# A change to a kernel

A Trainium2 kernel in Tile for eight cores. Each change is traced through the code before it is run; then its result is given, and at the end why.

## The inputs

From the reference program:

~~~python
D_MODEL = 1024
BATCH = 1
SEQ = 1024
DEPTH = 2
D_MIX = D_MODEL
CONV_WIDTH = D_MIX // 4
CONV_GROUPS = 4
CONV_K = 31
MLA_HEADS = 8
MLA_NOPE = 64
MLA_ROPE = 32
MLA_QK = MLA_NOPE + MLA_ROPE
MLA_V = 64
MLA_WIDTH = MLA_HEADS * MLA_V
Q_LORA = 768
KV_LORA = 256
ROPE_THETA = 10000.0
Q_BLOCK = 128
SG_WIDTH = D_MIX - CONV_WIDTH - MLA_WIDTH
SG_HEADS = 4
SG_HEAD_DIM = SG_WIDTH // SG_HEADS
SG_CHUNK = 128
IN_SIZES = (CONV_WIDTH, CONV_WIDTH, CONV_WIDTH,
            Q_LORA, KV_LORA, MLA_ROPE, MLA_WIDTH,
            SG_WIDTH, SG_WIDTH, SG_WIDTH)
IN_COLS = 3 * CONV_WIDTH + Q_LORA + KV_LORA + MLA_ROPE + MLA_WIDTH + 3 * SG_WIDTH
EPS = 1e-6
kernel_name = 'hybrid_conv_mla_sgu_parallel_heads'
_drawn_inputs = setup_float32
def setup_float32(seed: int = 0) -> dict:
    key = jax.random.key(0)
    ks = jax.random.split(key, 24)
    f32 = jnp.float32
    def nrm(k, shape, scale):
        return jax.random.normal(k, shape, f32) * scale
    def gain(k, shape):
        return 1.0 + 0.02 * jax.random.normal(k, shape, f32)
    L = DEPTH
    return {
        'x': jax.random.normal(ks[0], (BATCH, SEQ, D_MODEL), f32),
        'norm_g': gain(ks[1], (L, D_MODEL)),
        'w_in': nrm(ks[2], (L, D_MODEL, IN_COLS), D_MODEL ** -0.5),
        'conv_w': nrm(ks[3], (L, CONV_K, CONV_WIDTH), CONV_K ** -0.5),
        'conv_b': nrm(ks[4], (L, CONV_WIDTH), 0.01),
        'conv_ln_g': gain(ks[5], (L, CONV_WIDTH)),
        'conv_ln_b': nrm(ks[6], (L, CONV_WIDTH), 0.01),
        'conv_pw_w': nrm(ks[7], (L, CONV_WIDTH, CONV_WIDTH), CONV_WIDTH ** -0.5),
        'conv_pw_b': nrm(ks[8], (L, CONV_WIDTH), 0.01),
        'q_norm_g': gain(ks[9], (L, Q_LORA)),
        'w_uq': nrm(ks[10], (L, Q_LORA, MLA_HEADS * MLA_QK), Q_LORA ** -0.5),
        'kv_norm_g': gain(ks[11], (L, KV_LORA)),
        'w_ukv': nrm(ks[12], (L, KV_LORA, MLA_HEADS * (MLA_NOPE + MLA_V)), KV_LORA ** -0.5),
        'qk_q_g': gain(ks[13], (L, MLA_QK)),
        'qk_k_g': gain(ks[14], (L, MLA_QK)),
        'sg_ln_g': gain(ks[15], (L, SG_WIDTH)),
        'sg_ln_b': nrm(ks[16], (L, SG_WIDTH), 0.01),
        'sg_w': nrm(ks[17], (L, SG_HEADS, SG_CHUNK, SG_CHUNK), SG_CHUNK ** -0.5),
        'sg_b': 1.0 + nrm(ks[18], (L, SG_HEADS, SG_CHUNK), 0.1),
        'branch_norm_g': gain(ks[19], (L, D_MIX)),
        'w_out': nrm(ks[20], (L, D_MIX, D_MODEL), D_MIX ** -0.5),
    }
def setup_float32(seed=0):
    import zlib
    import numpy as np
    out = dict(_drawn_inputs(seed))
    spreads = {}
    factors = {'conv_b': 5.094,
     'conv_ln_g': 4.318,
     'conv_ln_b': 8.0,
     'conv_pw_b': 5.572,
     'q_norm_g': 4.163,
     'qk_q_g': 4.172,
     'qk_k_g': 4.588,
     'sg_ln_g': 8.0,
     'sg_ln_b': 27.406,
     'branch_norm_g': 2.699}
    for name, (base, spread) in spreads.items():
        noise = np.random.default_rng([zlib.crc32(name.encode()), seed]).standard_normal(out[name].shape)
        drawn = base * np.exp(spread * noise) if base else spread * noise
        out[name] = __import__('jax').numpy.asarray(drawn.astype(out[name].dtype))
    for name, factor in factors.items():
        out[name] = (out[name] * factor).astype(out[name].dtype)
    return out
def setup_inputs():
    return {k: jnp.asarray(v).astype(jnp.bfloat16) for k, v in setup_float32(0).items()}
~~~

## The kernel

This version passes the check below.

~~~python
import math
import numpy as np
import ml_dtypes
from concourse import mybir
import concourse.bass as bass
from concourse.replica_groups import get_dma_mask_from_physical, logical_to_physical_core_id
from concourse.libnrt import PhysicalAddress
BF = mybir.dt.bfloat16
HF = mybir.dt.float16
F32 = mybir.dt.float32
AF = mybir.ActivationFunctionType
ALU = mybir.AluOpType
AX = mybir.AxisListType
GROUPS = [list(range(8))]
EPS = 1e-6
H = 8
T = 128
NEG = -1.0e30
def input_shard_spec():
    return {"x": (None, ("core_a", "core_b", "hbm"), None)}
def _tables():
    half = 16
    inv = (10000.0 ** (-np.arange(half, dtype=np.float32) / half)).astype(np.float32)
    ang = np.arange(1024, dtype=np.float32)[:, None] * inv[None, :]
    cs = np.concatenate([np.cos(ang), np.sin(ang)], axis=1).astype(np.float32)
    ident = np.eye(128, dtype=np.float32)
    i = np.arange(128)
    mq = np.where(i[None, :] <= i[:, None], 0.0, NEG)
    mk = np.where(i[:, None] <= i[None, :], 0.0, NEG)
    tri = (i[:, None] <= i[None, :]).astype(np.float32)
    cb = np.concatenate([ident, mq, mk, tri], axis=1).astype(ml_dtypes.bfloat16)
    blk = np.zeros((4, 256), np.float32)
    for g in range(4):
        blk[g, g * 64:(g + 1) * 64] = 1.0
    return cs, cb, blk.astype(ml_dtypes.bfloat16)
class Clock:
    def __init__(self):
        self.reset()
    def reset(self):
        self.free, self.cur, self.eng = {"P": 0.0, "V": 0.0, "A": 0.0}, 0.0, None
    def use(self, eng, cost):
        hop = 0.0 if self.eng in (None, "P") and eng == "P" else (0.1 if eng == self.eng else 0.2)
        self.cur = max(self.free[eng], self.cur + hop) + cost
        self.free[eng], self.eng = self.cur, eng
class Timed:
    def __init__(self, eng, key, clock):
        self._e, self._k, self._c = eng, key, clock
    def __getattr__(self, name):
        f = getattr(self._e, name)
        if name in ("dma_start", "preload_act_table_set", "partition_id"):
            return f
        def call(*a, **k):
            r = f(*a, **k)
            o = k.get("out", a[0] if a else None)
            if name in ("tensor_reduce", "bn_stats"):
                o = k.get("in_", a[1] if len(a) > 1 else o)
            n = 1
            for d in o.shape[1:]:
                n *= d
            self._c.use(self._k, {"P": 0.02 + 0.00045 * n, "V": 0.08 + 0.00104 * n, "A": 0.09 + 0.00083 * n}[self._k])
            return r
        return call
class Plan:
    def __init__(self, clock):
        self.c, self.ev, self.jobs = clock, {}, []
    def start(self, lane, bonus=0.0, first=0.0):
        j = [list(lane), None, None, None, first, bonus]
        self.jobs.append(j)
        self._next(j)
    def mark(self, name, delay=0.0):
        self.ev[name] = self.c.cur + delay
    def _next(self, j):
        while True:
            if j[1] is None:
                if not j[0]:
                    self.jobs.remove(j)
                    return
                j[3], j[1] = j[0].pop(0)
            try:
                d = next(j[1])
                j[2] = (d,) if isinstance(d, str) else d
                return
            except StopIteration:
                self.ev[j[3]] = self.c.cur
                j[1] = None
    def run(self, until=None):
        while self.jobs and (until is None or until not in self.ev):
            best = None
            for j in self.jobs:
                eng, deps = j[2][0], j[2][1:]
                if any(d not in self.ev for d in deps):
                    continue
                rdy = max([j[4]] + [self.ev[d] for d in deps]) + 0.2
                t = max(self.c.free[eng], rdy)
                key = t - j[5]
                if best is None or key < best[0]:
                    best = (key, j, rdy)
            _, j, rdy = best
            self.c.cur, self.c.eng = rdy, None
            self._next(j)
            j[4] = self.c.cur
def kernel(tc, ins, outs):
    nc = tc.nc
    plan_clock = Clock()
    V, S, G, PE = Timed(nc.vector, "V", plan_clock), Timed(nc.scalar, "A", plan_clock), nc.gpsimd, Timed(nc.tensor, "P", plan_clock)
    cs_np, cb_np, blk_np = _tables()
    cs_d = nc.inline_tensor(cs_np, name="rope_cs")
    cb_d = nc.inline_tensor(cb_np, name="const_bf")
    blk_d = nc.inline_tensor(blk_np, name="const_blk")
    pid_sp = nc.sync.partition_id()
    pid_v = nc.vector.partition_id()
    import contextlib
    with contextlib.ExitStack() as es:
        cp = es.enter_context(tc.sbuf_pool(name="const", bufs=1))
        wp = es.enter_context(tc.sbuf_pool(name="wts", bufs=1))
        ap = es.enter_context(tc.sbuf_pool(name="act", bufs=1))
        sp = es.enter_context(tc.sbuf_pool(name="small", bufs=2))
        pp = es.enter_context(tc.psum_pool(name="ps", bufs=1))
        _n = [0]
        def ps(tag, shape=(128, 512), dt=F32):
            _n[0] += 1
            return pp.tile(list(shape), dt, tag=tag, bufs=1 if tag == "PV" else 2, name=f"{tag}{_n[0]}")
        def fl(lane, shape=(128, 512), dt=F32):
            _n[0] += 1
            return pp.tile(list(shape), dt, tag=f"fl{lane}" if lane < 2 else "tp", bufs=1, name=f"fl{_n[0]}")
        def tp(shape=(128, 1024), dt=HF):
            _n[0] += 1
            return pp.tile(list(shape), dt, tag="tp", bufs=1, name=f"tp{_n[0]}")
        def sm(n=1, dt=F32):
            _n[0] += 1
            return sp.tile([128, n], dt, bufs=1, name=f"sm{_n[0]}")
        x_sb = ap.tile([128, 1024], BF, tag="xbf", name="x_in")
        nc.sync.dma_start(out=x_sb[:], in_=ins["x"][0])
        cb = cp.tile([128, 512], BF, name="cb")
        nc.scalar.dma_start(out=cb[:], in_=cb_d[:, :])
        ident, mq, mk, tri = (cb[:, i * 128:(i + 1) * 128] for i in range(4))
        cs = cp.tile([128, 32], F32, name="cs")
        blk = cp.tile([4, 256], BF, name="blk")
        last, gate = [], [None]
        DATA = mybir.DependencyInfo(mybir.DependencyClass.Sync, mybir.DependencyReason.DATA)
        def wload(out, in_):
            d = nc.sync.dma_start(out=out, in_=in_)
            if len(last) >= 3:
                tc.add_manual_dep(d.ins, last[-3].ins.name, DATA, reason="throttle")
            if gate[0] is not None:
                tc.add_manual_dep(d.ins, gate[0].ins.name, DATA, reason="gate")
                gate[0] = None
            last.append(d)
        w_in = ins["w_in"]
        def win(l, name, c0, n, split=1):
            t = wp.tile([128, 8, n], BF, tag=name, name=f"{name}_{l}")
            ks = 8 // split
            for s in range(split):
                wload(t[:, s * ks:(s + 1) * ks, :],
                      w_in[l, s * ks * 128:(s + 1) * ks * 128, c0:c0 + n].rearrange("(k p) n -> p k n", p=128))
            return t
        W = [{}, {}]
        def load(l, *names):
            w = W[l]
            for nm in names:
                if nm == "kv":
                    w["kv"] = win(l, "wkv", 1536, 288)
                elif nm.startswith("cq"):
                    w[nm] = win(l, "w" + nm, 768 + 256 * int(nm[2]), 256)
                elif nm == "ukv":
                    w["ukv"] = wp.tile([128, 2, 1024], BF, tag="wukv", name=f"wukv_{l}")
                    wload(w["ukv"][:], ins["w_ukv"][l].rearrange("(k p) n -> p k n", p=128))
                elif nm == "uq":
                    w["uq"] = wp.tile([128, 6, 768], BF, tag="wuq", name=f"wuq_{l}")
                    for s in range(2):
                        wload(w["uq"][:, :, 384 * s:384 * s + 384],
                              ins["w_uq"][l, :, 384 * s:384 * s + 384].rearrange("(k p) n -> p k n", p=128))
                elif nm == "pw":
                    w["pw"] = wp.tile([128, 2, 256], BF, tag="wpw", name=f"wpw_{l}")
                    wload(w["pw"][:], ins["conv_pw_w"][l].rearrange("(k p) n -> p k n", p=128))
                elif nm == "out":
                    w["out"] = wp.tile([128, 8, 1024], BF, tag="wout", name=f"wout_{l}")
                    for k0, k1 in ((0, 2), (6, 8), (2, 4), (4, 6)):
                        wload(w["out"][:, k0:k1], ins["w_out"][l, k0 * 128:k1 * 128].rearrange("(k p) n -> p k n", p=128))
                else:
                    c0, n, sp_ = {"aag": (0, 512, 2), "uv": (2336, 512, 2), "zc": (512, 256, 1), "zs": (2848, 256, 1),
                                  "zm": (1824, 512, 2)}[nm]
                    w[nm] = win(l, "w" + nm, c0, n, sp_)
        def rows(nm):
            return ins[nm].rearrange("l (a b) -> (l a) b", b=128)
        Ra = cp.tile([32, 128], BF, name="Ra")
        nc.scalar.dma_start(out=Ra[0:16], in_=rows("norm_g"))
        nc.scalar.dma_start(out=Ra[16:28], in_=rows("q_norm_g"))
        nc.scalar.dma_start(out=Ra[28:32], in_=rows("kv_norm_g"))
        Rc = cp.tile([124, 128], BF, name="Rc")
        nc.gpsimd.dma_start(out=Rc[:], in_=ins["conv_w"].rearrange("l k (c b) -> (l k c) b", b=128))
        load(0, "kv")
        nc.sync.dma_start(out=cs[:], in_=cs_d[bass.ds(pid_sp * 128, 128), :])
        Rb = cp.tile([28, 128], BF, name="Rb")
        V.memset(Rb[:], 0.0)
        gq = nc.gpsimd
        gq.dma_start(out=Rb[24:26, 0:96], in_=ins["qk_q_g"][:, :])
        gq.dma_start(out=Rb[26:28, 0:96], in_=ins["qk_k_g"][:, :])
        gq.dma_start(out=Rb[0:16], in_=rows("branch_norm_g"))
        gq.dma_start(out=Rb[16:20], in_=rows("conv_ln_g"))
        gq.dma_start(out=Rb[20:24], in_=rows("conv_ln_b"))
        gb = cp.tile([128, 2, 2, 32], BF, name="gb")
        for j, nm in enumerate(("qk_q_g", "qk_k_g")):
            gq.dma_start(out=gb[:, j], in_=ins[nm][:, 64:96].unsqueeze(0).to_broadcast([128, 2, 32]))
        load(0, "cq0", "cq1", "ukv", "cq2", "uq", "aag")
        sgw = cp.tile([128, 8, 128], BF, name="sgw")
        nc.sync.dma_start(out=sgw[:], in_=ins["sg_w"].rearrange("l g t s -> t (l g) s"))
        nc.sync.dma_start(out=blk[:], in_=blk_d[:, :])
        sgb = cp.tile([4, 2, 128], BF, name="sgb")
        nc.sync.dma_start(out=sgb[:], in_=ins["sg_b"].rearrange("l g t -> g l t"))
        sgl = cp.tile([128, 2, 2, 256], BF, name="sgl")
        for j, nm in enumerate(("sg_ln_g", "sg_ln_b")):
            nc.sync.dma_start(out=sgl[:, j], in_=ins[nm][:, :].unsqueeze(0).to_broadcast([128, 2, 256]))
        cbias = cp.tile([1, 2, 2, 256], BF, name="cbias")
        for j, nm in enumerate(("conv_b", "conv_pw_b")):
            nc.sync.dma_start(out=cbias[:, j], in_=ins[nm][:, :].unsqueeze(0))
        S.preload_act_table_set("natural_log_exp_and_others")
        idh = cp.tile([128, 128], HF, name="idh")
        V.tensor_copy(idh[:], ident)
        eps = cp.tile([128, 1], F32, name="eps")
        V.memset(eps[:], EPS)
        ones = cp.tile([128, 128], BF, name="ones")
        V.memset(ones[:], 1.0)
        SC = 96.0 ** -0.5
        gla = cp.tile([128, 32], F32, name="gla")
        glb = cp.tile([128, 28], F32, name="glb")
        glc = cp.tile([128, 124], F32, name="glc")
        rt = [cp.tile([128, 4, 32], F32, name=f"rt{l}") for l in range(2)]
        rtb = [cp.tile([128, 2, 32], HF, name=f"rtb{l}") for l in range(2)]
        qsc = [cp.tile([128, 1], F32, name=f"qsc{l}") for l in range(2)]
        gbc = [cp.tile([128, 16, 128], HF, name=f"gbc{l}") for l in range(2)]
        wT = cp.tile([128, 8, 128], BF, name="wT")
        diags = [wp.tile([128, 2, 32, 128], BF, tag=f"diag{l}", name=f"diag{l}") for l in range(2)]
        def prep_a():
            gt = fl(0, (128, 1024), BF)
            PE.transpose(gt[:, 0:32], Ra[:, :], ident[0:32, 0:32])
            V.tensor_copy(gla[:], gt[:, 0:32])
        def prep_b():
            gt = fl(0, (128, 1024), BF)
            PE.transpose(gt[:, 0:28], Rb[:, :], ident[0:28, 0:28])
            V.tensor_copy(glb[:], gt[:, 0:28])
            for l in range(2):
                V.memset(qsc[l][:], SC)
                V.scalar_tensor_tensor(out=qsc[l][0:64], in0=glb[0:64, 24 + l:25 + l], scalar=SC,
                                       in1=glb[0:64, 26 + l:27 + l], op0=ALU.mult, op1=ALU.mult)
        def prep_r(l):
            c_, s_ = cs[:, 0:16], cs[:, 16:32]
            r = []
            for j in range(2):
                g1, g2 = gb[:, j, l, 0:16], gb[:, j, l, 16:32]
                r.append(G.tensor_tensor(out=rt[l][:, 2 * j, 0:16], in0=g1, in1=c_, op=ALU.mult))
                r.append(G.tensor_tensor(out=rt[l][:, 2 * j, 16:32], in0=g2, in1=c_, op=ALU.mult))
                r.append(G.tensor_tensor(out=rt[l][:, 2 * j + 1, 0:16], in0=g2, in1=s_, op=ALU.mult))
                r.append(G.tensor_scalar(out=rt[l][:, 2 * j + 1, 0:16], in0=rt[l][:, 2 * j + 1, 0:16], scalar1=-1.0,
                                         scalar2=None, op0=ALU.mult))
                r.append(G.tensor_tensor(out=rt[l][:, 2 * j + 1, 16:32], in0=g1, in1=s_, op=ALU.mult))
            r.append(G.tensor_copy(out=rtb[l][:], in_=rt[l][:, 0:2, :]))
            return r
        def bc_in(l, part):
            src = gla[:, 8 * l:8 * l + 8] if part == 0 else glb[:, 8 * l:8 * l + 8]
            return G.tensor_copy(out=gbc[l][:, 8 * part:8 * part + 8], in_=src.unsqueeze(2).to_broadcast([128, 8, 128]))
        def prep_c():
            gt = fl(0, (128, 1024), BF)
            PE.transpose(gt[:, 0:124], Rc[:, :], ident[0:124, 0:124])
            V.tensor_copy(glc[:], gt[:, 0:124])
        def prep_w(lane):
            wt = fl(lane, (128, 8, 128), BF)
            for h in range(8):
                PE.transpose(wt[:, h, :], sgw[:, h, :], ident)
            V.tensor_tensor(out=wT[:], in0=wt[:], in1=tri.unsqueeze(1).to_broadcast([128, 8, 128]), op=ALU.mult)
        def diag_tt(l, c, k0, k1, eng):
            sc = glc[:, 62 * l:62 * l + 62].rearrange("p (k c) -> p c k", c=2)[:, c, k0:k1]
            return eng.tensor_tensor(out=diags[l][:, c, k0:k1, :], in0=ident.unsqueeze(1).to_broadcast([128, k1 - k0, 128]),
                              in1=sc.unsqueeze(2).to_broadcast([128, k1 - k0, 128]), op=ALU.mult)
        def rs(in_, n, scale, outs_):
            L = sm(n)
            S.activation(L[:], in_, AF.Ln, bias=eps[:], scale=scale)
            res = []
            for m, b in outs_:
                o = sm(n)
                if b is None:
                    S.activation(o[:], L[:], AF.Exp, scale=m)
                else:
                    S.activation(o[:], L[:], AF.Exp, scale=m, bias=b)
                res.append(o)
            return L, res
        def sigm(in_, n, scale, lane):
            _n[0] += 1
            e = ap.tile([128, n], F32, tag=f"sg{n}_{lane}", name=f"sg{_n[0]}")
            yield "A"
            S.activation(e[:], in_, AF.Exp, scale=scale)
            yield "A"
            S.activation(e[:], e[:], AF.Ln, bias=1.0)
            yield "A"
            S.activation(e[:], e[:], AF.Exp, scale=-1.0)
            return e
        kvsrc = ap.tile([128, 8, 192], HF, name="kvsrc")
        qsrc = ap.tile([128, 8, 128], HF, name="qsrc")
        V.memset(qsrc[96:128], 0.0)
        V.memset(kvsrc[96:128, :, 0:128], 0.0)
        V.memset(kvsrc[96:97, :, 0:128], 1.0)
        def spin(n):
            d = ps("S", (128, 512))
            for _ in range(n):
                PE.matmul(d[:, 0:128], ones[:], ones[:], start=True, stop=True)
        def a2a(dst, src, stream, pat="R p S f -> S p R f", rep=False):
            with tc.collective(replica_groups=GROUPS, shared_outs=[dst], sems=1, stream=stream) as cc:
                (recv,) = cc.sems
                kw = {"repeat": pat} if rep else {"rearrange": pat}
                inc = cc.remote_dma_broadcast_einops(dst, src, remote_sem=recv, **kw)
                cc.wait_inc(recv, inc, acquire=[dst])
                return cc.last_trigger
        ORD = mybir.DependencyInfo(mybir.DependencyClass.NoSync, mybir.DependencyReason.DATA)
        def pool_after(insts, trig):
            for x in insts:
                tc.add_manual_dep(x.ins, trig.ins.name, ORD, reason="pool order")
        pool_jobs = []
        class St:
            pass
        def tok_bc(ap_, n, m):
            return ap_.unsqueeze(2).to_broadcast([128, n, m])
        def layer(l, x_cur, lanes):
            w = W[l]
            z = St()
            plan = Plan(plan_clock)
            hT = ap.tile([128, 8, 128], HF, tag="hT", name=f"hT{l}")
            junk = ap.tile([128, 1024], BF, tag="junk", name=f"junk{l}")
            z.yT = ap.tile([128, 8, 128], HF, tag="yT", name=f"yT{l}")
            z.xp = ap.tile([128, 1024], F32, tag="xp", name=f"xp{l}")
            rstd, rstd2, nhL, nrstd = sm(), sm(), sm(), sm()
            def proj(p, nm, c0=0, step=2):
                for k in range(8):
                    if k % step == 0:
                        yield ("P", "w:" + nm)
                    n = w[nm].shape[2]
                    PE.matmul(p[:, c0:c0 + n], hT[:, k, :], w[nm][:, k, :], start=(k == 0), stop=(k == 7))
            def f_aag(i):
                pa = fl(i)
                yield from proj(pa, "aag")
                sa = yield from sigm(pa[:, 256:512], 256, nrstd[:], i)
                yield "V"
                u = ap.tile([128, 256], HF, tag="u", name=f"u{l}")
                V.scalar_tensor_tensor(out=u[:], in0=pa[:, 0:256], scalar=rstd[:], in1=sa[:], op0=ALU.mult, op1=ALU.mult)
                yield "P"
                put = fl(i, (128, 8, 128), HF)
                for c in range(2):
                    PE.transpose(put[:, c, :], u[:, c * 128:(c + 1) * 128], idh)
                yield "V"
                z.ub = ap.tile([128, 2, 160], HF, tag="ub", name=f"ub{l}")
                V.tensor_copy(z.ub[:, :, 30:158], put[:, 0:2, :])
                hs = ap.tile([128, 2, 32], HF, tag="hs", name=f"hs{l}")
                G.memset(hs[:], 0.0)
                G.tensor_copy(out=hs[:, :, 0:30], in_=z.ub[:, :, 128:158])
                z.hd = ap.tile([128, 9, 64], HF, tag="hd", name=f"hd{l}")
                G.memset(z.hd[:, 0, :], 0.0)
                z.htrig = a2a(z.hd[:, 1:9, :], hs[:].rearrange("p a b -> p (a b)"), f"h{l}", pat="R p f -> S p R f", rep=True)
                plan.mark("halo", 2.8)
                if l == 0:
                    a = [bc_in(0, 1)]
                    a += [bc_in(1, 1), bc_in(1, 0)] + prep_r(1)
                    for c in range(2):
                        for k in range(0, 31, 4):
                            a.append(diag_tt(1, c, k, min(k + 4, 31), G))
                    pool_after(a, z.htrig)
            def f_uv(i):
                puv = fl(i)
                yield from proj(puv, "uv")
                yield "A"
                gsq = ap.tile([128, 512], F32, tag="gsq", name=f"gsq{l}")
                S.activation(gsq[:], puv[:], AF.Square, scale=rstd[:])
                yield "V"
                V.tensor_scalar(out=gsq[:], in0=gsq[:], scalar1=2 * 0.7978845608 * 0.044715, scalar2=2 * 0.7978845608,
                                op0=ALU.mult, op1=ALU.add)
                yield "V"
                V.scalar_tensor_tensor(out=gsq[:], in0=puv[:], scalar=rstd[:], in1=gsq[:], op0=ALU.mult, op1=ALU.mult)
                sg = yield from sigm(gsq[:], 512, -1.0, i)
                yield "V"
                z.gu = ap.tile([128, 512], F32, tag="gu", name=f"gu{l}")
                V.scalar_tensor_tensor(out=z.gu[:, 256:512], in0=puv[:, 256:512], scalar=rstd[:], in1=sg[:, 256:512],
                                       op0=ALU.mult, op1=ALU.mult)
                yield "V"
                bn, mv = sm(6), sm(2)
                V.bn_stats(bn[:], z.gu[:, 256:512])
                yield "V"
                V.bn_aggr(mv[:], bn[:])
                yield "A"
                L_ = sm()
                S.activation(L_[:], mv[:, 1:2], AF.Ln, bias=eps[:])
                yield "A"
                rsg = sm()
                S.activation(rsg[:], L_[:], AF.Exp, scale=-0.5)
                yield "V"
                V.scalar_tensor_tensor(out=z.gu[:, 0:256], in0=puv[:, 0:256], scalar=rstd[:], in1=sg[:, 0:256],
                                       op0=ALU.mult, op1=ALU.mult)
                yield "V"
                z.vn = ap.tile([128, 256], HF, tag="vn", name=f"vn{l}")
                V.tensor_scalar(out=z.vn[:], in0=z.gu[:, 256:512], scalar1=mv[:, 0:1], scalar2=rsg[:],
                                op0=ALU.subtract, op1=ALU.mult)
                yield "V"
                V.tensor_tensor(out=z.vn[:], in0=z.vn[:], in1=sgl[:, 0, l], op=ALU.mult)
                yield "V"
                V.tensor_tensor(out=z.vn[:], in0=z.vn[:], in1=sgl[:, 1, l], op=ALU.add)
            def f_zz(i):
                pz = fl(i)
                yield from proj(pz, "zc", 0, 4)
                yield from proj(pz, "zs", 256, 4)
                sz = yield from sigm(pz[:], 512, nrstd[:], i)
                yield "V"
                z.gz = ap.tile([128, 512], HF, tag="gz", name=f"gz{l}")
                V.scalar_tensor_tensor(out=z.gz[:], in0=pz[:], scalar=rstd[:], in1=sz[:], op0=ALU.mult, op1=ALU.mult)
            def f_zm(i):
                pzm = fl(i)
                yield from proj(pzm, "zm")
                szm = yield from sigm(pzm[:], 512, nrstd[:], i)
                yield "V"
                z.gm = ap.tile([128, 512], HF, tag="gm", name=f"gm{l}")
                V.scalar_tensor_tensor(out=z.gm[:], in0=pzm[:], scalar=rstd[:], in1=szm[:], op0=ALU.mult, op1=ALU.mult)
            def norm_rows(y, n, j0, tag):
                yield "A"
                ss, L_, r_ = sm(), sm(), sm()
                S.activation(junk[:, j0:j0 + n], y[:], AF.Square, accum_out=ss[:])
                yield "A"
                S.activation(L_[:], ss[:], AF.Ln, bias=eps[:], scale=1.0 / n)
                yield "A"
                S.activation(r_[:], L_[:], AF.Exp, scale=-0.5)
                yield "V"
                yn = ap.tile([128, n], HF, tag=tag, name=f"{tag}{l}")
                V.tensor_scalar(out=yn[:], in0=y[:], scalar1=r_[:], scalar2=None, op0=ALU.mult)
                return yn
            def f_mix(i):
                yield ("V", "uv", "zz")
                V.tensor_tensor(out=z.gu[:, 0:256], in0=z.gu[:, 0:256], in1=z.gz[:, 256:512], op=ALU.mult)
                yield ("P", "wT")
                pmx = fl(i)
                PE.matmul(pmx[:, 0:256], sgb[:, l, :], blk[:, :], start=True, stop=False)
                for h in range(4):
                    PE.matmul(pmx[:, h * 64:(h + 1) * 64], wT[:, 4 * l + h, :], z.vn[:, h * 64:(h + 1) * 64], start=False, stop=(h == 3))
                yield "V"
                ys = ap.tile([128, 256], F32, tag="ys", name=f"ys{l}")
                V.tensor_tensor(out=ys[:], in0=z.gu[:, 0:256], in1=pmx[:, 0:256], op=ALU.mult)
                ysn = yield from norm_rows(ys, 256, 0, "ysn")
                yield "P"
                pys = fl(i, (128, 8, 128), HF)
                for c in range(2):
                    PE.transpose(pys[:, c, :], ysn[:, c * 128:(c + 1) * 128], idh)
                yield "V"
                V.tensor_tensor(out=z.yT[:, 6:8], in0=pys[:, 0:2], in1=gbc[l][:, 14:16], op=ALU.mult)
            def f_conv(i):
                yield ("V", "halo")
                V.tensor_copy(z.ub[:, :, 0:30],
                              z.hd[:, bass.ds(pid_v, 1), :].rearrange("p o (a b) -> p (o a) b", a=2)[:, :, 0:30])
                dg = diags[l]
                pcv = fl(i)
                for c in range(2):
                    o = pcv[:, c * 128:(c + 1) * 128]
                    for k in range(31):
                        if k % 8 == 0:
                            yield "P"
                        PE.matmul(o, z.ub[:, c, k:k + 128], dg[:, c, k, :], start=(k == 0), stop=False)
                    PE.matmul(o, ones[0:1, :], cbias[:, 0, l, c * 128:(c + 1) * 128], start=False, stop=True)
                bn2, mv2 = sm(6), sm(2)
                yield "V"
                V.bn_stats(bn2[:], pcv[:, 0:256])
                yield "V"
                V.bn_aggr(mv2[:], bn2[:])
                yield "A"
                L_, rcl = sm(), sm()
                S.activation(L_[:], mv2[:, 1:2], AF.Ln, bias=eps[:])
                yield "A"
                S.activation(rcl[:], L_[:], AF.Exp, scale=-0.5)
                yield "V"
                cn = ap.tile([128, 256], HF, tag="cn", name=f"cn{l}")
                V.tensor_scalar(out=cn[:], in0=pcv[:, 0:256], scalar1=mv2[:, 0:1], scalar2=rcl[:],
                                op0=ALU.subtract, op1=ALU.mult)
                yield "P"
                pct = fl(i, (128, 8, 128), HF)
                for c in range(2):
                    PE.transpose(pct[:, c, :], cn[:, c * 128:(c + 1) * 128], idh)
                yield "V"
                cl = ap.tile([128, 2, 128], F32, tag="cl", name=f"cl{l}")
                for c in range(2):
                    V.tensor_scalar(out=cl[:, c, :], in0=pct[:, c, :], scalar1=glb[:, 16 + 2 * l + c:17 + 2 * l + c],
                                    scalar2=glb[:, 20 + 2 * l + c:21 + 2 * l + c], op0=ALU.mult, op1=ALU.add)
                clf = cl[:].rearrange("p a b -> p (a b)")
                scl = yield from sigm(clf, 256, -1.0, i)
                yield "V"
                csl = ap.tile([128, 2, 128], HF, tag="csl", name=f"csl{l}")
                V.tensor_tensor(out=csl[:].rearrange("p a b -> p (a b)"), in0=clf, in1=scl[:], op=ALU.mult)
                yield ("P", "w:pw")
                ppw = fl(i)
                for c in range(2):
                    PE.matmul(ppw[:, 0:256], csl[:, c, :], w["pw"][:, c, :], start=(c == 0), stop=False)
                PE.matmul(ppw[:, 0:256], ones[0:1, :], cbias[:, 1, l, :], start=False, stop=True)
                yield ("V", "zz")
                yc = ap.tile([128, 256], F32, tag="yc", name=f"yc{l}")
                V.tensor_tensor(out=yc[:], in0=ppw[:, 0:256], in1=z.gz[:, 0:256], op=ALU.mult)
                ycn = yield from norm_rows(yc, 256, 256, "ycn")
                yield "P"
                pyc = fl(i, (128, 8, 128), HF)
                for c in range(2):
                    PE.transpose(pyc[:, c, :], ycn[:, c * 128:(c + 1) * 128], idh)
                yield "V"
                V.tensor_tensor(out=z.yT[:, 0:2], in0=pyc[:, 0:2], in1=gbc[l][:, 8:10], op=ALU.mult)
            def f_po(i):
                for n in range(2):
                    yield ("P", "mix", "conv", "w:out")
                    po = fl(i)
                    for j, k in enumerate((6, 7, 0, 1)):
                        if j == 2:
                            yield "P"
                        PE.matmul(po[:], z.yT[:, k, :], w["out"][:, k, n * 512:(n + 1) * 512], start=(j == 0), stop=(j == 3))
                    yield "V"
                    V.tensor_tensor(out=z.xp[:, n * 512:(n + 1) * 512], in0=po[:], in1=x_cur[:, n * 512:(n + 1) * 512], op=ALU.add)
            def f_late(i):
                yield "P"
                prep_w(i)
                plan.mark("wT")
            gens = dict(aag=f_aag, uv=f_uv, zz=f_zz, zm=f_zm, mix=f_mix, conv=f_conv, po=f_po, late=f_late)
            xt = tp((128, 8, 128), BF if l == 0 else HF)
            ssx = sm()
            S.activation(junk[:], x_cur[:], AF.Square, accum_out=ssx[:])
            for n in range(2):
                for k in range(4 * n, 4 * n + 4):
                    PE.transpose(xt[:, k, :], x_cur[:, k * 128:(k + 1) * 128], ident if l == 0 else idh)
                V.tensor_tensor(out=hT[:, 4 * n:4 * n + 4], in0=xt[:, 4 * n:4 * n + 4],
                                in1=tok_bc(gla[:, 4 * n:4 * n + 4], 4, 128) if l == 0 else gbc[l][:, 4 * n:4 * n + 4],
                                op=ALU.mult)
            L = sm()
            S.activation(L[:], ssx[:], AF.Ln, bias=eps[:], scale=1.0 / 1024)
            S.activation(rstd[:], L[:], AF.Exp, scale=-0.5)
            S.activation(rstd2[:], L[:], AF.Exp, scale=-1.0)
            V.tensor_scalar(out=nhL[:], in0=L[:], scalar1=-0.5, scalar2=None, op0=ALU.mult)
            V.tensor_scalar(out=nrstd[:], in0=rstd[:], scalar1=-1.0, scalar2=None, op0=ALU.mult)
            if l == 0:
                prep_b()
            pk = ps("PV")
            for c in range(2):
                for k in range(8):
                    PE.matmul(pk[:, c * 128:(c + 1) * 128], w["kv"][:, k, c * 128:(c + 1) * 128], hT[:, k, :],
                              start=(k == 0), stop=(k == 7))
            for k in range(8):
                PE.matmul(pk[:, 256:288], hT[:, k, :], w["kv"][:, k, 256:288], start=(k == 0), stop=(k == 7))
            ckg = ap.tile([128, 2, 128], HF, tag="ckg", name=f"ckg{l}")
            cks = ap.tile([128, 2, 128], HF, tag="cks", name=f"cks{l}")
            krss, krj = sm(), sm(32)
            kr, krt, krr = sm(32), sm(32), sm(32)
            V.tensor_tensor(out=ckg[:], in0=pk[:, 0:256].rearrange("p (a b)->p a b", a=2),
                            in1=tok_bc(gla[:, 28 + 2 * l:30 + 2 * l], 2, 128), op=ALU.mult)
            S.activation(cks[:].rearrange("p a b -> p (a b)"), pk[:, 0:256], AF.Square, scale=1.0 / 16)
            S.activation(krr[:], pk[:, 256:288], AF.Copy)
            S.activation(krj[:], krr[:], AF.Square, accum_out=krss[:])
            def kr_ev(E):
                V.tensor_tensor(out=krb[:], in0=krss[:], in1=rstd2[:], op=ALU.mult)
                E.tensor_tensor(out=krt[:, 0:16], in0=krr[:, 16:32], in1=rt[l][:, 3, 0:16], op=ALU.mult)
                E.tensor_tensor(out=krt[:, 16:32], in0=krr[:, 0:16], in1=rt[l][:, 3, 16:32], op=ALU.mult)
                E.tensor_tensor(out=kr[:], in0=krr[:], in1=rt[l][:, 2, :], op=ALU.mult)
                E.tensor_tensor(out=kr[:], in0=kr[:], in1=krt[:], op=ALU.add)
            pqc = []
            def cq_mm(i):
                pq = ps("T", (128, 3, 128))
                for cc_ in range(3):
                    c = 3 * i + cc_
                    wq, co = w[f"cq{c // 2}"], (c % 2) * 128
                    for k in range(8):
                        PE.matmul(pq[:, cc_, :], wq[:, k, co:co + 128], hT[:, k, :], start=(k == 0), stop=(k == 7))
                pqc.append(pq)
            def cq_ev(i):
                pq = pqc[i]
                V.tensor_tensor(out=cqg[:, 3 * i:3 * i + 3], in0=pq[:],
                                in1=tok_bc(gla[:, 16 + 6 * l + 3 * i:19 + 6 * l + 3 * i], 3, 128), op=ALU.mult)
                return lambda: S.activation(cqs[:, 3 * i:3 * i + 3], pq[:], AF.Square, scale=768.0 ** -0.5)
            cqg = ap.tile([128, 6, 128], HF, tag="cqg", name=f"cqg{l}")
            cqs = ap.tile([128, 6, 128], HF, tag="cqs", name=f"cqs{l}")
            def kv_mm():
                for k in range(2):
                    PE.matmul(pkn[:], ckg[:, k, :], uk[:, k, :, 0:64], start=(k == 0), stop=(k == 1))
                for k in range(2):
                    PE.matmul(pv[:], ckg[:, k, :], uk[:, k, :, 64:128], start=(k == 0), stop=(k == 1))
            pkn = ps("S", (128, 8, 64))
            pv = ps("S", (128, 8, 64))
            uk = w["ukv"][:].rearrange("p k (h d) -> p k h d", h=8)
            Lkv, lnskv, skv, skv2 = sm(), sm(), sm(), sm()
            ksq = ap.tile([128, 8, 64], F32, tag="ksq", name=f"ksq{l}")
            kss, krb, ssk = sm(8), sm(), sm(8)
            kf = ap.tile([128, 8, 96], HF, tag="kf", name=f"kf{l}")
            def k_s():
                for k in range(2):
                    PE.matmul(pk[:, 400:401], cks[:, k, :], ones[:, 0:1], start=(k == 0), stop=(k == 1))
                S.activation(Lkv[:], pk[:, 400:401], AF.Ln, bias=eps[:], scale=rstd2[:])
                V.tensor_scalar(out=lnskv[:], in0=Lkv[:], scalar1=-0.5, scalar2=nhL[:], op0=ALU.mult, op1=ALU.add)
                S.activation(skv2[:], lnskv[:], AF.Exp, scale=2.0)
            def k_a():
                S.activation(ksq[:], pkn[:], AF.Square)
                V.tensor_reduce(out=kss[:], in_=ksq[:], axis=AX.X, op=ALU.add)
            fks = []
            def k_b():
                V.tensor_scalar(out=ssk[:], in0=kss[:], scalar1=skv2[:], scalar2=krb[:], op0=ALU.mult, op1=ALU.add)
                _, f_ = rs(ssk[:], 8, 1.0 / 96, [(-0.5, lnskv[:]), (-0.5, nhL[:])])
                fks.extend(f_)
            def k_c():
                fk, krs = fks
                V.tensor_tensor(out=kf[:, :, 0:64], in0=pkn[:], in1=tok_bc(fk[:], 8, 64), op=ALU.mult)
                (V if l == 0 else G).tensor_tensor(out=kf[:, :, 64:96], in0=kr[:].unsqueeze(1).to_broadcast([128, 8, 32]),
                                in1=tok_bc(krs[:], 8, 32), op=ALU.mult)
            def k_t():
                ptk = tp((128, 8, 128))
                for h in range(8):
                    PE.transpose(ptk[0:96, h, :], kf[:, h, :], idh)
                return ptk
            kvd = ap.tile([128, 8, 256], HF, tag="kvd", name=f"kvd{l}")
            G.memset(kvd[:, :, 192:193], 1.0)
            lnsq, Lq, sq2 = sm(), sm(), sm()
            def q_s():
                for k in range(6):
                    PE.matmul(pk[:, 401:402], cqs[:, k, :], ones[:, 0:1], start=(k == 0), stop=(k == 5))
                S.activation(Lq[:], pk[:, 401:402], AF.Ln, bias=eps[:], scale=rstd2[:])
                V.tensor_scalar(out=lnsq[:], in0=Lq[:], scalar1=-0.5, scalar2=nhL[:], op0=ALU.mult, op1=ALU.add)
                S.activation(sq2[:], lnsq[:], AF.Exp, scale=2.0)
            cq_mm(0)
            sq0 = cq_ev(0)
            kv_mm()
            k_a()
            sq0()
            k_s()
            kr_ev(V if l == 0 else G)
            cq_mm(1)
            k_b()
            sq1 = cq_ev(1)
            sq1()
            k_c()
            S.activation(skv[:], lnskv[:], AF.Exp)
            qf = ap.tile([128, 8, 96], HF, tag="qf", name=f"qf{l}")
            t2 = ap.tile([128, 8, 32], HF, tag="t2", name=f"t2{l}")
            qd = ap.tile([128, 8, 128], HF, tag="qd", name=f"qd{l}")
            qss = sm(8)
            pqs = []
            def hb(t, a, b):
                return t[:, a:b].unsqueeze(1).to_broadcast([128, 4, b - a])
            def q_mm(i):
                pq = ps("T", (128, 4, 96))
                for k in range(6):
                    PE.matmul(pq[:], cqg[:, k, :], w["uq"][:, k, 384 * i:384 * i + 384], start=(k == 0), stop=(k == 5))
                pqs.append(pq)
            def q_sq(i):
                qsq = ap.tile([128, 4, 96], F32, tag="qsq", bufs=2, name=f"qsq{l}{i}")
                S.activation(qsq[:], pqs[i][:], AF.Square, scale=96.0 ** -0.5)
                V.tensor_reduce(out=qss[:, 4 * i:4 * i + 4], in_=qsq[:], axis=AX.X, op=ALU.add)
            def q_n():
                _, (fq,) = rs(qss[:], 8, sq2[:], [(-0.5, lnsq[:])])
                for i in range(2):
                    sl = slice(4 * i, 4 * i + 4)
                    V.tensor_tensor(out=qf[:, sl], in0=pqs[i][:], in1=tok_bc(fq[:, sl], 4, 96), op=ALU.mult)
            def q_r(i, E):
                sl = slice(4 * i, 4 * i + 4)
                E.tensor_tensor(out=t2[:, sl, 0:16], in0=qf[:, sl, 80:96], in1=hb(rtb[l][:, 1, :], 0, 16), op=ALU.mult)
                E.tensor_tensor(out=t2[:, sl, 16:32], in0=qf[:, sl, 64:80], in1=hb(rtb[l][:, 1, :], 16, 32), op=ALU.mult)
                E.tensor_tensor(out=qf[:, sl, 64:96], in0=qf[:, sl, 64:96], in1=hb(rtb[l][:, 0, :], 0, 32), op=ALU.mult)
                E.tensor_tensor(out=qf[:, sl, 64:96], in0=qf[:, sl, 64:96], in1=t2[:, sl], op=ALU.add)
            def q_t(i):
                for h in range(4 * i, 4 * i + 4):
                    PE.transpose(z.ptq[0:96, h, :], qf[:, h, :], idh)
            q_mm(0)
            q_sq(0)
            q_mm(1)
            q_s()
            q_sq(1)
            q_n()
            def arrive(*names):
                for nm in names:
                    plan.ev["w:" + nm] = ARR[l][nm]
            def m_qk():
                yield "P"
                ptk = k_t()
                yield "A"
                S.activation(kvsrc[:, :, 128:192], pv[:], AF.Copy, scale=skv[:])
                S.activation(kvsrc[0:96, :, 0:128], ptk[0:96], AF.Copy)
                a2a(kvd[:, :, 0:192], kvsrc[:], f"kv{l}")
                plan.mark("kvd", 2.7)
                if l == 0:
                    load(0, "uv")
                    arrive("uv")
                yield "V"
                q_r(0, V)
                q_r(1, V)
                yield "P"
                z.ptq = tp((128, 8, 128))
                q_t(0)
                q_t(1)
                yield "V"
                gate[0] = V.tensor_scalar(out=qsrc[0:96], in0=z.ptq[0:96], scalar1=qsc[l][0:96], scalar2=None, op0=ALU.mult)
                qtrig = a2a(qd[:], qsrc[:], f"q{l}")
                plan.mark("qd", 2.3)
                if l == 0:
                    pool_after([diag_tt(0, 1, k, min(k + 4, 31), G) for k in range(16, 31, 4)], qtrig)
                    load(0, "zc", "zs", "zm", "pw", "out")
                    arrive("zc", "zs", "zm", "pw", "out")
                    load(1, "kv", "cq0", "cq1", "cq2")
                else:
                    load(1, "out")
                    arrive("out")
            osrc = ap.tile([128, 8, 64], HF, tag="osrc", name=f"osrc{l}")
            order = list(range(7, -1, -1))
            mbs, pts, po_t, stl = {}, {}, {}, {}
            tiles = [(i, t) for i in order for t in range((i + 4) // 4)]
            def m_S():
                for n, (i, t) in enumerate(tiles):
                    yield ("P", "kvd", "qd") + ((f"x{n - 2}",) if n >= 2 else ())
                    nk = (i + 1) * 128
                    wd = min(512, nk - 512 * t)
                    st = ps("S")
                    dg = (t == i // 4)
                    PE.matmul(st[:, 0:wd].rearrange("p (a b) -> p a b", b=128), qd[0:96, i, :],
                              kvd[0:96, 4 * t:4 * t + wd // 128, 0:128], start=True, stop=not dg)
                    if dg:
                        PE.matmul(st[:, wd - 128:wd], ident, mq, start=False, stop=True)
                    stl[n] = st[:, 0:wd]
                    plan.mark(f"s{n}")
            def m_X():
                mx = None
                for n, (i, t) in enumerate(tiles):
                    yield ("V", f"s{n}")
                    if t == 0:
                        mb, mx = sm(1, HF), sm(2)
                        mbs[i] = mb
                    if i < 4:
                        V.tensor_reduce(out=mb[:], in_=stl[n], axis=AX.X, op=ALU.max, negate=True)
                        plan.mark(f"x{n}")
                    else:
                        V.tensor_reduce(out=mx[:, t:t + 1], in_=stl[n], axis=AX.X, op=ALU.max)
                        plan.mark(f"x{n}")
                        if t == 1:
                            V.tensor_scalar(out=mb[:], in0=mx[:, 0:1], scalar1=mx[:, 1:2], scalar2=-1.0, op0=ALU.max, op1=ALU.mult)
                    if t == i // 4:
                        plan.mark(f"b{i}")
            def m_M(g):
                yield ("P",) + tuple(f"b{i}" for i in range(4 * g, 4 * g + 4))
                pm = ps("T" if g else "S")
                for i in range(4 * g, 4 * g + 4):
                    o = (i % 4) * 128
                    PE.matmul(pm[96:97, o:o + 128], mbs[i][:], idh[:], start=True, stop=True)
                yield "A"
                S.activation(qd[96:97, 4 * g:4 * g + 4, :], pm[96:97, :].rearrange("p (a b) -> p a b", b=128), AF.Copy)
                plan.mark(f"M{g}")
            ptl = {}
            def m_T():
                for n, (i, t) in enumerate(tiles):
                    yield ("P", f"M{i // 4}") + ((f"e{n - 2}",) if n >= 2 else ()) + ((f"V{i + 3}",) if i + 3 < 8 else ())
                    if t == 0:
                        pts[i] = ap.tile([128, 8, 128], HF, tag="pT", bufs=3, name=f"pT{l}{i}")
                    nb = min(4, i + 1 - 4 * t)
                    st = ps("T")
                    for j in range(4 * t, 4 * t + nb):
                        o = st[:, (j - 4 * t) * 128:(j - 4 * t + 1) * 128]
                        PE.matmul(o, kvd[0:97, j, 0:128], qd[0:97, i, :], start=True, stop=(j != i))
                        if j == i:
                            PE.matmul(o, ident, mk, start=False, stop=True)
                    ptl[n] = (st, nb)
                    plan.mark(f"t{n}")
            def m_E():
                for n, (i, t) in enumerate(tiles):
                    yield ("A", f"t{n}")
                    st, nb = ptl[n]
                    S.activation(pts[i][:, 4 * t:4 * t + nb, :], st[:, 0:nb * 128].rearrange("p (a b) -> p a b", b=128), AF.Exp)
                    plan.mark(f"e{n}")
            def m_V():
                for i in order:
                    g = i // 4
                    yield ("P", f"e{max(n for n, (a, _) in enumerate(tiles) if a == i)}")
                    if g not in po_t:
                        po_t[g] = ps("PV" if g else "S")
                    po = po_t[g][:, 0:260].rearrange("p (a b) -> p a b", a=4)
                    for j in range(i + 1):
                        PE.matmul(po[:, i % 4, :], pts[i][:, j, :], kvd[:, j, 128:193], start=(j == 0), stop=(j == i))
                    plan.mark(f"V{i}")
                    if i % 4 == 0:
                        yield "V"
                        ri = sm(4)
                        V.reciprocal(ri[:], po[:, :, 64])
                        gate[0] = V.tensor_tensor(out=osrc[:, 4 * g:4 * g + 4, :], in0=po[:, :, 0:64],
                                                  in1=tok_bc(ri[:], 4, 64), op=ALU.mult)
            od = ap.tile([128, 8, 64], HF, tag="od", name=f"od{l}")
            plan_clock.reset()
            plan_clock.free["V"] = 1.5
            arrive(*(("aag",) if l == 0 else ("aag", "pw", "uv", "zc", "zs", "zm")))
            if l == 1:
                plan.ev["wT"] = 0.0
            gens = dict(aag=f_aag, uv=f_uv, zz=f_zz, zm=f_zm, mix=f_mix, conv=f_conv, po=f_po, late=f_late)
            for nm, g_ in (("qk", m_qk()), ("V", m_V()), ("T", m_T()), ("E", m_E()), ("M1", m_M(1)), ("M0", m_M(0)),
                           ("S", m_S()), ("X", m_X())):
                plan.start([("j" + nm, g_)], bonus=0.4)
            for i, names in enumerate(lanes):
                plan.start([(nm, gens[nm](i)) for nm in names], bonus=0.2 if i == 0 else 0.0, first=5.0 if i == 2 else 0.0)
            plan.run(until="jV")
            a2a(od[:], osrc[:], f"o{l}")
            if l == 0:
                load(1, "ukv", "uq", "aag", "pw", "uv", "zc", "zs", "zm")
            plan.run()
            spin(20)
            ym = ap.tile([128, 512], HF, tag="ym", name=f"ym{l}")
            V.tensor_tensor(out=ym[:], in0=od[:].rearrange("p a b -> p (a b)"), in1=z.gm[:], op=ALU.mult)
            ssm = sm()
            S.activation(junk[:, 512:1024], ym[:], AF.Square, accum_out=ssm[:])
            _, (r_m,) = rs(ssm[:], 1, 1.0 / 512, [(-0.5, None)])
            pym = tp((128, 8, 128))
            for c in range(4):
                PE.transpose(pym[:, c, :], ym[:, c * 128:(c + 1) * 128], idh)
            V.tensor_tensor(out=z.yT[:, 2:6], in0=pym[:, 0:4], in1=gbc[l][:, 10:14], op=ALU.mult)
            xn = ap.tile([128, 1024], HF if l == 0 else BF, tag="xf" if l == 0 else "xbf", name=f"xn{l}")
            for n in range(2):
                po = ps("S")
                for j, k in enumerate(range(2, 6)):
                    PE.matmul(po[:], z.yT[:, k, :], w["out"][:, k, n * 512:(n + 1) * 512], start=(j == 0), stop=(j == 3))
                V.scalar_tensor_tensor(out=xn[:, n * 512:(n + 1) * 512], in0=po[:], scalar=r_m[:],
                                       in1=z.xp[:, n * 512:(n + 1) * 512], op0=ALU.mult, op1=ALU.add)
            return xn
        LANES = [[["aag", "conv", "po"], ["late", "uv", "mix"], ["zz", "zm"]], [["aag", "conv", "po"], ["uv", "mix"], ["zz", "zm"]]]
        ARR = [dict(aag=0.0, uv=3.0, zc=6.5, zs=8.0, zm=11.0, pw=12.0, out=18.0),
               dict(aag=0.0, uv=0.0, zc=0.0, zs=0.0, zm=0.0, pw=0.0, out=12.0)]
        ET = mybir.EngineType
        with tc.manual_schedule(engines={ET.PE, ET.DVE, ET.Activation, ET.SP}):
            spin(60)
            prep_a()
            prep_c()
            prep_r(0)
            for c in range(2):
                for k in range(0, 16 if c else 31, 4):
                    diag_tt(0, c, k, min(k + 4, 31), G)
            x1 = layer(0, x_sb, LANES[0])
            xo = layer(1, x1, LANES[1])
        xg = [wp.tile([128, 8, 512], BF, tag=f"diag{n}", name=f"xg{n}") for n in range(2)]
        out_v = outs[0][0].rearrange("(r p) f -> p r f", p=128)
        with tc.collective(replica_groups=GROUPS, shared_outs=[g[:] for g in xg], sems=2, stream="fin") as cc:
            for arm in tc.SwitchCoreId([ET.Pool], n=256):
                r = arm.logical % 8
                base = arm.logical - r
                phys = [logical_to_physical_core_id(base + i, arm.node_id_4) for i in range(8)]
                masks = [get_dma_mask_from_physical(p, phys[0]) for p in phys]
                pa = PhysicalAddress.from_phys(phys[0], node_id=arm.node_id_4)
                for n in range(2):
                    cc.remote_dma(xg[n][:, r, :], xo[:, n * 512:(n + 1) * 512], remote_sem=cc.sems[n], pid=pa.pnc,
                                  routing_id=pa.rid, dma_engine_mask=masks[r])
                if r == 0:
                    for n in range(2):
                        cc.wait_inc(cc.sems[n], sum(bin(m).count("1") for m in masks), acquire=[xg[n][:]])
                        nc.gpsimd.dma_start(out=out_v[:, :, n * 512:(n + 1) * 512], in_=xg[n][:])
~~~

## The check

Each version is built for the chip and then run in the instruction-level simulator with its race detector on. The run must end, and the outputs must be finite and agree with the reference within bounds. A version can fail by a data race, a semaphore race, a deadlock, NaN or inf, wrong values, a read of memory that it has not written, or a refusal by the build. The simulator fills memory that was never written with NaN and refuses most reads of bytes that still belong to an earlier tile. Tile gives a tile its slot at its first write; tiles of one tag take their slots in the order in which the code first writes them, while other ready work may be reordered; a deadlock over slots is found when the kernel is built. The race detector takes semaphore waits and drains, with what follows from them, as order. Queue order serves between TensorE's matmuls and transposes, except in the row-tile case below; on another engine it does not order a compute instruction's write after an earlier compute instruction's read, whatever the distance. It also counts as data races, when nothing orders them, two engines on one PSUM bank and 32-partition quadrant, reads included; two matmuls from different row tiles of one tiling mode into one bank and quadrant; and two Pool instructions in which different Q7 cores both read or both write the same 16 partitions, the cores being counted from each operand's start partition. A wait on an engine's compute instruction covers its earlier compute instructions. Most reads of SBUF or PSUM bytes last written under another tensor's name are refused, padding included.

## Change 1, to the kernel above

~~~diff
--- before.py
+++ after.py
@@ -63,8 +63,8 @@
 class Plan:
     def __init__(self, clock):
         self.c, self.ev, self.jobs = clock, {}, []
-    def start(self, lane, bonus=0.0, first=0.0):
-        j = [list(lane), None, None, None, first, bonus]
+    def start(self, lane, prio=0, first=0.0):
+        j = [list(lane), None, None, None, first, prio]
         self.jobs.append(j)
         self._next(j)
     def mark(self, name, delay=0.0):
@@ -85,17 +85,15 @@
                 j[1] = None
     def run(self, until=None):
         while self.jobs and (until is None or until not in self.ev):
-            best = None
+            best = []
             for j in self.jobs:
                 eng, deps = j[2][0], j[2][1:]
                 if any(d not in self.ev for d in deps):
                     continue
                 rdy = max([j[4]] + [self.ev[d] for d in deps]) + 0.2
-                t = max(self.c.free[eng], rdy)
-                key = t - j[5]
-                if best is None or key < best[0]:
-                    best = (key, j, rdy)
-            _, j, rdy = best
+                best.append((max(self.c.free[eng], rdy), -j[5], len(best), eng, j, rdy))
+            first = min(best)
+            _, _, _, _, j, rdy = min((b for b in best if b[3] == first[3] and b[0] <= first[0] + 0.1), key=lambda b: b[1:3])
             self.c.cur, self.c.eng = rdy, None
             self._next(j)
             j[4] = self.c.cur
@@ -787,9 +785,9 @@
             gens = dict(aag=f_aag, uv=f_uv, zz=f_zz, zm=f_zm, mix=f_mix, conv=f_conv, po=f_po, late=f_late)
             for nm, g_ in (("qk", m_qk()), ("V", m_V()), ("T", m_T()), ("E", m_E()), ("M1", m_M(1)), ("M0", m_M(0)),
                            ("S", m_S()), ("X", m_X())):
-                plan.start([("j" + nm, g_)], bonus=0.4)
+                plan.start([("j" + nm, g_)], prio=9 if nm == "qk" else 4)
             for i, names in enumerate(lanes):
-                plan.start([(nm, gens[nm](i)) for nm in names], bonus=0.2 if i == 0 else 0.0, first=5.0 if i == 2 else 0.0)
+                plan.start([(nm, gens[nm](i)) for nm in names], prio=(6, 3, 2)[i], first=5.0 if i == 2 else 0.0)
             plan.run(until="jV")
             a2a(od[:], osrc[:], f"o{l}")
             if l == 0:
~~~

### Trace

1. Hunks in order.
- `Plan.start`: parameter `bonus` becomes `prio`, stored in `j[5]`. No buffer is touched.
- `Plan.run`: the pick by `key = t - j[5]` becomes two stages. The earliest `(t, -prio, index)` gives `first`. Then, among jobs of the same engine with `t` at most 0.1 later, the highest prio wins. This decides the order in which the PE, DVE, Activation and SP instructions are emitted.
- `layer`: qk gets 9, the other attention jobs 4, the lanes 6, 3 and 2. `first=5.0` stays on lane 2. Tags whose first-write order can move: `fl0`, `fl1`, `tp`, `S`, `T`, `PV`.

2. Python legality. Tuples hold `len(best)` as the third field, which is unique, so the comparison never reaches `eng` or the list `j`. The second `min` always sees `first` itself. No shape, index or semaphore changes, so only order remains in question.

3. Which tags are shared between jobs? `fl` uses `tag=f"fl{lane}" if lane < 2 else "tp"`. Lane 2 (zz, then zm) therefore shares `tp`, `bufs=1`, with `ptk = tp(...)` and `z.ptq = tp(...)` in `m_qk`. Lane 0 owns `fl0` and lane 1 owns `fl1`; each lane is sequential. The question is whether lane 2 can write its `tp` tile between the qk steps.

4. Layer 0. `f_zz` first yields `("P", "w:zc")`. `w:zc` enters `plan.ev` only in `arrive("zc", "zs", "zm", "pw", "out")`, at the end of `m_qk`, after `z.ptq` is written and its reader `gate[0] = V.tensor_scalar(... in0=z.ptq[0:96] ...)` is emitted. So pz follows ptq there whatever the priorities are. That closes for layer 0.

5. Layer 1. `arrive(*... ("aag", "pw", "uv", "zc", "zs", "zm"))` runs before the plan starts, all at 0.0. The only brake on lane 2 is `first=5.0`, giving a ready time of 5.2. The clock has to be run by hand. Start: free P=0, A=0, V=1.5. Until qk marks `qd`, the jobs S, X, T, E, V and M lack their events, so only qk and the three lanes compete.

6. First trips.
- qk P, t=0.2: eight transposes of n=128 cost 0.0776 each; P is free at 0.821. Next is A, ready at 1.021.
- aag, t=0.821: two matmuls of n=512 cost 0.2504 each; P 1.322, ready again at 1.522.
- qk A, t=1.021: hop 0.2 plus 0.515, then 0.1 plus 0.940; A 2.776. `kvd` is marked at 5.476. Next is V, ready at 2.976.
- uv, t=1.322 (aag at 1.522 is outside the 0.1 window): P 1.822.
- aag to 2.323, uv to 2.824, aag to 3.325 (its third chunk).

7. Middle trips. qk V is at t=2.976, earlier than uv on P at 3.325. `q_r(0, V)` and `q_r(1, V)` make eight operations: four of n=64 at 0.1466, four of n=128 at 0.2131, hops 0.2+7×0.1. The sum is 2.339, so V ends at 5.314. The next qk step, which writes `z.ptq`, is P, ready at 5.514.
- uv third chunk: P 3.826. aag fourth: P 4.326, then A ready at 4.526. uv fourth: P 4.827, then A ready at 5.027.
- aag A at 4.526: n=256 costs 0.302 plus hop 0.2, A 5.029. uv A at 5.029: A 5.742 (aag's next A step is at 5.229, outside the window).

8. The deciding pick. Candidates: lane 2 on P at max(4.827, 5.2)=5.2; qk on P at max(4.827, 5.514)=5.514; aag on A at 5.742; uv on V at 5.942. `first` is lane 2 at 5.2. The filter `b[0] <= first[0] + 0.1` admits P jobs up to 5.3, so qk at 5.514 is excluded and its prio 9 does not count. Under the old key the same two numbers would give 5.514−0.4=5.114 against 5.2, and qk would go first. That agrees with the old code passing.

9. What lane 2 emits. `proj(pz, "zc", 0, 4)` issues k=0..3 with n=256, 4×0.1352=0.541; P 5.741. It then yields, ready at 5.941. The next candidates are qk at 5.741, aag A at 5.742, lane 2 at 5.941 and uv on V at 5.942. qk is picked and emits `z.ptq = tp(...)`, `q_t(0)`, `q_t(1)`.

10. Does that order stall? `tc.manual_schedule(engines={ET.PE, ...})` keeps PE in code order: pz zc k=0..3, ptq transposes, then pz zc k=4..7 and zs. pz takes the single `tp` slot at its first write. ptq's first transpose needs that slot, released only after every access to pz. Those include the later pz matmuls on the same PE queue, and the `sigm` Exp and `V.scalar_tensor_tensor` into `z.gz` that follow them. PE waits at ptq for matmuls queued behind ptq. The Trainium skill's PSUM page says matmuls start and complete in program order, so the later ones cannot pass. This is a cycle.

11. Can ptk loosen it? ptk is the tile before pz in `tp`; its reader `S.activation(kvsrc[0:96, :, 0:128], ptk[0:96], AF.Copy)` is emitted at 1.021, so pz gets the slot without trouble. That only lets PE reach the blocked transpose.

12. Remaining places. `S` and `T` keep their event guards `x{n-2}`, `e{n-2}` and `V{i+3}`. `m_M(0)` and `m_V` for group 0 take `S` tiles as before, behind `b` and `e` events. No wait was removed from the emitted instructions, so data ordering still comes from Tile's tracking. Nothing there is met before the cycle at build.

13. Forecast. The slot cycle on `tp` in layer 1 follows from a deterministic plan, with 0.2 beyond the 0.1 window, and it does not depend on run-time schedule. A deadlock over slots, found when the kernel is built, is expected.

Verdict before the run: it deadlocks (chance of passing: 4 in 100).

### Result

The version deadlocked.

~~~text
concourse.bass_interp.DeadlockException: Deadlock detected!
Tile xg1_1842 (needed by I-1844, InstRemoteDMABroadcastHostgenTriggerAnt from kernel.py::830) is waiting for a slot of tag 'diag1' of pool 'wts' (bufs=1); all of that tag's slots are held by diag1_183.
Tile tp168_1359 (needed by I-1360, InstMatmult from kernel.py::53) is waiting for a slot of tag 'tp' of pool 'ps' (bufs=1); all of that tag's slots are held by fl165_1310.
If the tiles on a line above must be live at the same time, raise bufs= for their tag or give some of them another tag.
Core 0, ins I-1361, InstMatmult from kernel.py::53 deadlocked waiting for instruction I-1360, InstMatmult from kernel.py::53 to start in instruction I-1361
Core 0, ins I-1362, InstMatmult from kernel.py::53 deadlocked waiting for instruction I-1360, InstMatmult from kernel.py::53 to start in instruction I-1362
Core 0, ins I-1364, InstMatmult from kernel.py::53 deadlocked waiting for instruction I-1361, InstMatmult from concourse/kernels/
~~~

## Trying a fix

Steps 8 to 10 found it: `tp168_1359`, refused at I-1360, is layer 1's `z.ptq`, and its holder `fl165_1310` is lane 2's half-emitted `pz`. The `xg1_1842` line is likely a consequence, and the message is cut. Lane 2 must wait until `m_qk` ends.

~~~diff
--- before.py
+++ after.py
@@ -400,4 +400,5 @@
                 V.tensor_tensor(out=z.vn[:], in0=z.vn[:], in1=sgl[:, 1, l], op=ALU.add)
             def f_zz(i):
+                yield ("P", "jqk")
                 pz = fl(i)
                 yield from proj(pz, "zc", 0, 4)
~~~

`jqk` enters `plan.ev` only when `m_qk` ends, after `z.ptq` and its reader are emitted, so `pz` follows both in `tp`. `m_qk` needs nothing from lane 2, so the plan cannot run out of candidates. Lane 2 is sequential, and `fl0` and `fl1` have one lane each; `S`, `T` and `PV` keep their guards. The priorities stay. The remaining risk is an order of Pool or collective work that the build hid. Chance of passing: 88 in 100.

The patched version passed the check.

The run confirms that `yield ("P", "jqk")` cures the `tp` cycle with the new pick and priorities kept, and that no second fault was hidden behind it; the patched version was not run on a chip. It gives up any emission of `zc` matmuls before the last step of `m_qk` in layer 1. In layer 0 `w:zc` already forced that order. No other printed place needs the same event.

## Why change 1 failed

The rule that decides the case is that a tile of a tag with one slot holds it from its first write until its last access, while `manual_schedule` fixes the order on PE. Two jobs may therefore take turns on `tp` only where no access of the first tile, readers included, is queued behind an instruction that waits for the second tile. Emitting all of the first tile's accesses before the other's first write ensures that. That a slot is taken at the first write comes from the check's text, its holder from the message, the order from the code.

Before the change a margin protected these lines, not an event. `bonus=0.4` made qk's key 5.114, while lane 2 had no bonus and could not fall below 5.2.

On a chip. The build stops while the instructions are being ordered, so no program exists and nothing reaches a chip.

The trace in hindsight. Step 8 decided it, and steps 9 and 10 hold. Recounting the clock gives the same figures: 0.821, 2.776, 5.314, 5.742 and 5.741.

Step 1 is false in "Tags whose first-write order can move: `fl0`, `fl1`, `tp`, `S`, `T`, `PV`". Within the plan `fl0`, `fl1` and `PV` each belong to one lane or job; step 3 corrects `fl0` and `fl1`. Events fix the order on the other two: on `T`, `m_M(1)` comes before `m_T` through `M1`; on `S`, `m_M(0)` comes after all of `m_S` through `b0`, and before `m_V`'s tile through `M0`. Only `tp` can move.

Step 8's comparison with the old key used the new run's numbers; the old schedule was not traced there. Step 12 stands: the patched version keeps the new pick and the same guards on `S` and `T`, and it passes.

To carry over. When a change alters how jobs are picked for a fixed engine order, list the tags that several jobs share, those with one slot first, and check that an event, not only a time or priority margin, keeps one job's tile from starting between another's steps.
